# A change to a kernel

A Trainium2 kernel in Tile for eight cores. Each change is traced through the code before it is run; then its result is given, and at the end why.

## The inputs

From the reference program:

~~~python
D_MODEL = 1024
BATCH = 1
SEQ = 256
DEPTH = 2
POOL_WINDOWS = (2, 4, 8, 16)
POOL_GROUP_DIM = D_MODEL // 8
POOL_WIDTH = POOL_GROUP_DIM * len(POOL_WINDOWS)
ATTN_HEADS = 8
ATTN_HEAD_DIM = 64
ATTN_WIDTH = ATTN_HEADS * ATTN_HEAD_DIM
DILATED_BRANCHES = ((128, 1), (512, 4), (2048, 16))
ATTN_BLOCK = 128
EVEN_IN_WIDTH = POOL_WIDTH + 3 * ATTN_WIDTH
MIX_WIDTH = POOL_WIDTH + ATTN_WIDTH
SSM_EXPAND = 2
SSM_INNER = SSM_EXPAND * D_MODEL
SSM_HEAD_DIM = 64
SSM_HEADS = SSM_INNER // SSM_HEAD_DIM
SSM_GROUPS = 8
SSM_STATE = 128
SSM_CONV = 4
SSM_CHUNK = 128
SSM_CONV_DIM = SSM_INNER + 2 * SSM_GROUPS * SSM_STATE
SSM_IN_WIDTH = SSM_INNER + SSM_CONV_DIM + SSM_HEADS
PEER_HEADS = 8
PEER_N_KEYS = 128
PEER_N_EXPERTS = PEER_N_KEYS * PEER_N_KEYS
PEER_KEY_DIM = 256
PEER_HALF = PEER_KEY_DIM // 2
PEER_TOPK = 16
PEER_TOKEN_BLOCK = 128
PEER_V_SCALE = PEER_HEADS ** -0.5
N_EVEN = (DEPTH + 1) // 2
N_ODD = DEPTH // 2
EPS = 1e-6
~~~

The reference program's inputs, by name, type and shape, before any split over the cores:

~~~text
x: bfloat16 [1, 256, 1024]
attn_norm: bfloat16 [2, 1024]
ffn_norm: bfloat16 [2, 1024]
even_w_in: bfloat16 [1, 1024, 2048]
pool_w: bfloat16 [1, 4, 128, 128]
pool_scale: bfloat16 [1, 512]
q_gain: bfloat16 [1, 64]
k_gain: bfloat16 [1, 64]
even_w_out: bfloat16 [1, 1024, 1024]
ssm_w_in: bfloat16 [1, 1024, 6176]
conv_w: bfloat16 [1, 4, 4096]
conv_b: bfloat16 [1, 4096]
dt_bias: bfloat16 [1, 32]
a_log: bfloat16 [1, 32]
d_skip: bfloat16 [1, 32]
gate_gain: bfloat16 [1, 2048]
ssm_w_out: bfloat16 [1, 2048, 1024]
peer_w_q: bfloat16 [2, 1024, 2048]
peer_sub_keys: bfloat16 [2, 2, 128, 128]
peer_u: bfloat16 [2, 16384, 1024]
peer_v: bfloat16 [2, 16384, 1024]
~~~

## The kernel

This version passes the check below. Parts that the changes do not touch are left out, as marked.

~~~python
import numpy as np
import ml_dtypes
from concourse import mybir
import concourse.bass as bass
AX = ("core_a", "core_b", "hbm")
BF = mybir.dt.bfloat16
FH = mybir.dt.float16
F32 = mybir.dt.float32
I32 = mybir.dt.int32
OP = mybir.AluOpType
ACT = mybir.ActivationFunctionType
ALL = [list(range(8))]
EPS = 1e-6
ENGS = {mybir.EngineType.PE, mybir.EngineType.Activation, mybir.EngineType.DVE, mybir.EngineType.Pool, mybir.EngineType.SP}
DBG = None
def input_shard_spec():
    return {
        "pool_w": (None, ("core_a", "core_b"), "hbm", None),
        "pool_scale": (None, ("core_a", "core_b")),
        "dt_bias": (None, AX),
        "a_log": (None, AX),
        "d_skip": (None, AX),
# ... lines 23 to 67 left out
def kernel(tc, ins, outs):
    nc = tc.nc
    V, A, P, T, SP = nc.vector, nc.scalar, nc.gpsimd, nc.tensor, nc.sync
# ... lines 71 to 75 left out
    with ExitStack() as es:
# ... lines 77 to 80 left out
        def acc(shape=(128, 512), dt=F32):
            return psA.tile(list(shape), dt, name="acc", tag="acc")
        def mmt(shape=(128, 512), dt=F32):
            return psB.tile(list(shape), dt, name="mmt", tag="mmt")
# ... lines 85 to 88 left out
        rA = [pr.tile([128, 1024], FH, name=f"rA{i}") for i in range(4)]
        rH = [[pr.tile([128, 8, 128], FH, name=f"rH{i}{a}") for a in range(2)] for i in range(3)]
        rO = [pr.tile([128, 1024], BF, name=f"rO{i}") for i in range(2)]
        rI = [pr.tile([128, 48], FH, name=f"rI{i}") for i in range(4)]
        rG = [pr.tile([128, 8, 256], FH, name=f"rG{i}") for i in range(2)]
        shared = rA + rH[0] + rH[1] + rH[2] + rO + rI + rG
        cc = es.enter_context(tc.collective(replica_groups=ALL, shared_outs=[t[:] for t in shared], sems=40))
        semi = iter(cc.sems)
        trig = {}
        SYNC = mybir.DependencyInfo(mybir.DependencyClass.Sync, mybir.DependencyReason.DATA)
        def xfer(name, dst, src, **kw):
            s = next(semi)
            inc = cc.remote_dma_broadcast_einops(dst, src, remote_sem=s, **kw)
            trig[name] = cc.last_trigger
            cc.wait_inc(s, inc, acquire=[dst])
        def gate(dma, name):
            if name:
                t = trig[name] if isinstance(name, str) else name
                tc.add_manual_dep(dma.ins, getattr(t, "ins", t).name, SYNC, reason="dma turn")
        es.enter_context(tc.manual_schedule(engines=ENGS))
        def phase(name):
            cm = tc.sbuf_pool(name=name, bufs=1, reuse_waits="tile")
            return cm, cm.__enter__()
        m0cm, m0 = phase("m0")
        g3 = pw.tile([128, 3, 8], BF, name="g3")
        gA0 = m0.tile([128, 8], BF, name="gA0")
        ct = pw.tile([128, 384 + 768 + 256], mybir.dt.uint16, name="ct")
        idt = pw.tile([128, 128], mybir.dt.uint16, name="idt")
        xt = [m0.tile([128, 1024], BF, name=f"xt{a}") for a in range(2)]
# ... lines 118 to 122 left out
        w0 = m0.tile([128, 8, 4, 64], BF, name="w0")
# ... lines 124 to 127 left out
        vrB = pw.tile([32, 128], BF, name="vrB")
# ... lines 129 to 142 left out
        ht = m0.tile([128, 1152], mybir.dt.uint16, name="ht")
# ... lines 144 to 146 left out
        pwt = m0.tile([64, 128], BF, name="pwt")
        SP.dma_start(out=pwt[:], in_=ins["pool_w"][0, 0])
        wo_g = m0.tile([128, 1024], BF, name="wo_g")
        SP.dma_start(out=wo_g[:], in_=ins["even_w_out"][0, bass.ds((pid // 2) * 128, 128), :])
        wo_h = m0.tile([128, 1024], BF, name="wo_h")
        SP.dma_start(out=wo_h[64:128, :], in_=ins["even_w_out"][0, bass.ds(pid * 64 + 512, 64), :])
        xo = m0.tile([32, 1024], BF, name="xo")
        for a in range(2):
            SP.dma_start(out=xo[a * 16:(a + 1) * 16, :], in_=ins["x"][0, bass.ds(pid * 16 + a * 128, 16), :])
        u_tiles = {}
        u_next = {0: 0, 1: 0}
        u_pe = set()
        UT = {}
        VV = {}
        lands = {}
        def load_u(layer, j0, n, g, land=None, dve=True):
            t = None
            if land is not None:
                t = lands.get((layer, land))
                if t is None:
                    t = lands[layer, land] = puv.tile([128, 4, 1024], BF, name=f"v{land}", tag=f"v{land}")
            off = (j0 - 6) % 4
            for i in range(0, n, 2):
                if land is None:
                    t = pu.tile([128, 2, 1024], BF, name="un", tag="un")
                o = off + i if land is not None else 0
                gi = g[i // 2] if isinstance(g, list) else g
                if dve:
                    src = ins["peer_u"][layer, (j0 + i) * 128:(j0 + i + 2) * 128].rearrange("(e p) (b c) -> b p e c", p=32, b=4)
                    for b in range(4):
                        gate(SP.dma_start(out=t[32 * b:32 * b + 32, o:o + 2].rearrange("p j (e c) -> p (j e) c", e=4), in_=src[b]), gi)
                else:
                    src = ins["peer_u"][layer].rearrange("(j p) d -> p j d", p=128)
                    gate(SP.dma_start(out=t[:, o:o + 2], in_=src[:, j0 + i:j0 + i + 2]), gi)
                for q in range(2):
                    u_tiles[layer, j0 + i + q] = (t, o + q)
        def load_v(layer, q, g):
            src = ins["peer_v"][layer].rearrange("(j p) d -> p j d", p=128)
            v_ = puv.tile([128, 4, 1024], BF, name=f"v{q}", tag=f"v{q}")
            gate(SP.dma_start(out=v_[:], in_=src[:, 4 * q:4 * q + 4]), g)
            VV[layer, q] = v_
        pend = []
        def fill_pe(layer, n):
            for _ in range(n):
                j = u_next[layer]
                if j >= 16:
                    return
                u_next[layer] += 1
                if j % 4 == 0:
                    UT[layer, j // 4] = puv.tile([128, 4, 8, 128], BF, name=f"ut{j // 4}", tag=f"ut{j // 4}")
                pt = psT.tile([128, 8, 128], BF, name="pt", tag="pt")
                un, uj = u_tiles[layer, j]
                uv = un[:, uj].rearrange("e (p k) -> e k p", k=8)
                for k in range(8):
                    T.transpose(pt[:, k], uv[:, k], identb)
                u_pe.add((layer, j))
                pend.append((UT[layer, j // 4][:, j % 4], pt))
        def fill_dve(layer, n):
            for _ in range(n):
                j = u_next[layer]
                u_next[layer] += 1
                if j % 4 == 0:
                    UT[layer, j // 4] = puv.tile([128, 4, 8, 128], BF, name=f"ut{j // 4}", tag=f"ut{j // 4}")
                un, uj = u_tiles[layer, j]
                src = un[:, uj].bitcast(F32).rearrange("p (e i q) -> p q e i", e=4, q=4)
                V.transpose(UT[layer, j // 4][:, j % 4].rearrange("p k e -> p (k e)").bitcast(F32).rearrange("p (q e i) -> p q e i", q=4, e=4), src)
        def ut(layer, j, k):
            t = UT[layer, j // 4][:, j % 4]
            if (layer, j) in u_pe:
                return t[:, k]
            return t.rearrange("p k e -> p (k e)").rearrange("p (q e h) -> p q h e", q=4, h=2)[:, k // 2, k % 2]
        def fill_ev(eng):
            for e in eng:
                if not pend:
                    return
                dst, pt = pend.pop(0)
                if e == "A":
                    A.copy(dst, pt[:])
                else:
                    V.tensor_copy(dst, pt[:])
        def fill(layer, n, eng="AV"):
            for i in range(n):
                fill_pe(layer, 1)
                fill_ev(eng[i % len(eng)])
        wqs = [pw.tile([128, 8, 256], BF, name="wq0", tag="wq")]
        kr = pw.tile([128, 4, 128], BF, name="kr")
        SP.dma_start(out=wqs[0][:], in_=ins["peer_w_q"][0].rearrange("(p k) e -> p k e", k=8))
        SP.dma_start(out=kr[:], in_=ins["peer_sub_keys"].rearrange("l i k e -> k (l i) e"))
        load_u(0, 0, 6, "", dve=False)
        vr2 = pw.tile([32, 128], BF, name="vr2")
        V.memset(vr2[:], 0.0)
        wx = pw.tile([128, 8, 512], BF, name="wx")
        wz = pw.tile([128, 8, 260], BF, name="wz")
        wso = pw.tile([128, 2, 1024], BF, name="wso")
        hp = pw.tile([128, 3, 4], BF, name="hp")
        wsrc = ins["ssm_w_in"][0].rearrange("(p k) e -> p k e", k=8)
        def load_ssm_small():
            for i, nm in enumerate(("dt_bias", "a_log", "d_skip")):
                SP.dma_start(out=hp[:, i], in_=ins[nm][:, :].to_broadcast([128, 4]))
            for s in range(4):
                off = pid * 256 + s * 128 if s < 2 else pid * 128 + (2048 if s == 2 else 3072)
                SP.dma_start(out=vr2[4 * s:4 * s + 4, :], in_=ins["conv_w"][0, :, bass.ds(off, 128)])
                SP.dma_start(out=vr2[16 + s:17 + s, :], in_=ins["conv_b"][:, bass.ds(off, 128)])
            SP.dma_start(out=vr2[20:22, :], in_=ins["gate_gain"].rearrange("o (k p) -> (o k) p", p=128))
        def load_ssm_in(i, g):
            if i == 0:
                gate(SP.dma_start(out=wz[:, :, 256:260], in_=wsrc[:, :, bass.ds(pid * 4 + 6144, 4)]), g)
                gate(SP.dma_start(out=wx[:, :, 256:384], in_=wsrc[:, :, bass.ds(pid * 128 + 4096, 128)]), g)
            elif i == 1:
                gate(SP.dma_start(out=wx[:, :, 384:512], in_=wsrc[:, :, bass.ds(pid * 128 + 5120, 128)]), g)
            elif i == 2:
                gate(SP.dma_start(out=wx[:, :, 0:256], in_=wsrc[:, :, bass.ds(pid * 256 + 2048, 256)]), g)
            else:
                gate(SP.dma_start(out=wz[:, :, 0:256], in_=wsrc[:, :, bass.ds(pid * 256, 256)]), g)
        def load_wso(g):
            gate(SP.dma_start(out=wso[:], in_=ins["ssm_w_out"][0].rearrange("(c p) d -> p c d", p=128)), g)
        def load_wq1(g):
            wqs.append(pw.tile([128, 8, 256], BF, name="wq1", tag="wq"))
            gate(SP.dma_start(out=wqs[1][:], in_=ins["peer_w_q"][1].rearrange("(p k) e -> p k e", k=8)), g)
        wz0 = m0.tile([128, 512], BF, name="wz0")
        V.memset(wz0[:], 0.0)
        def warm(n, late=False):
            wps = acc()
            for _ in range(n):
                T.matmul(wps[:], ones16 if late else wz0[:, 0:128], c16[:, 0:4].rearrange("p c f -> p (c f)") if late else wz0[:], start=True, stop=True)
        warm(7)
        epsc = pw.tile([128, 1], F32, name="epsc")
        V.memset(epsc[:], EPS)
        ssq = m0.tile([128, 2], F32, name="ssq")
        junk = m0.tile([128, 1024], BF, name="junk")
        xg = m0.tile([128, 2, 8, 128], FH, name="xg")
        rx = m0.tile([128, 2], F32, name="rx")
        kk = m0.tile([128, 2, 64], F32, name="kk")
        lnx = m0.tile([128, 2], F32, name="lnx")
        gAf = m0.tile([128, 8], F32, name="gAf")
# ... lines 282 to 297 left out
        av = m0.tile([128, 2, 2, 64], FH, name="av")
        qkn = m0.tile([128, 2, 2, 64], FH, name="qkn")
        sq2 = m0.tile([128, 4], F32, name="sq2")
        lq = m0.tile([128, 4], F32, name="lq")
        rq = m0.tile([128, 4], F32, name="rq")
        rqx = m0.tile([128, 4], F32, name="rqx")
        junk2 = m0.tile([128, 64], BF, name="junk2")
        junk3 = m0.tile([128, 64], BF, name="junk3")
        vt = pw.tile([128, 32], F32, name="vt")
        gq = pw.tile([64, 1], F32, name="gq")
# ... lines 308 to 320 left out
        pwT = m0.tile([128, 64], FH, name="pwT")
        wcat = m0.tile([128, 1024], FH, name="wcat")
        P.tensor_copy(wcat[64:128, :], wo_h[64:128, :])
        qT = m0.tile([64, 256], FH, name="qT")
        kT = m0.tile([64, 256], FH, name="kT")
# ... lines 326 to 338 left out
        warm(2)
        T.matmul(wps2[0][:], pwT[:], wo_g[:, 0:512], start=True, stop=True)
        A.copy(wcat[0:64, 0:512], wps2[0][:])
        for a in range(2):
            V.tensor_tensor(qkn[:, a], prj[a][:, 1:3], rqx[:, 2 * a:2 * a + 2].unsqueeze(2).to_broadcast([128, 2, 64]), op=OP.mult)
            for i in range(2):
                T.transpose(pqk[:, i, a * 128:(a + 1) * 128], qkn[:, a, i], ident)
        T.matmul(wps2[1][:], pwT[:], wo_g[:, 512:1024], start=True, stop=True)
        V.tensor_scalar_mul(qT[:], pqk[:, 0], gq[:, 0:1])
        A.copy(kT[:], pqk[:, 1])
# ... lines 349 to 351 left out
        sc = [acc((128, 128)), acc((128, 256))]
        T.matmul(sc[0][:], qT[:, 0:128], kT[:, 0:128], start=True, stop=True)
        T.matmul(sc[1][:], qT[:, 128:256], kT[:], start=True, stop=True)
        catp = acc((128, 256))
        T.matmul(catp[0:64, :], av[:, 0, 0], pm[:, 0:256], start=True, stop=False)
        T.matmul(catp[0:64, 128:256], av[:, 1, 0], pm[:, 256:384], start=False, stop=True)
        warm(2)
        sb = [m0.tile([128, 128], F32, name="sb0"), m0.tile([128, 256], F32, name="sb1")]
        mx = m0.tile([128, 2], F32, name="mx")
        nmx = m0.tile([128, 2], F32, name="nmx")
        pr_t = [m0.tile([128, 128], FH, name="pr0"), m0.tile([128, 256], FH, name="pr1")]
        lsum = m0.tile([128, 2], F32, name="lsum")
        rl = m0.tile([128, 2], F32, name="rl")
        dg = m0.tile([128, 2, 128], FH, name="dg")
        pTp = [acc((128, 128)), acc((128, 256))]
        pT = [m0.tile([128, 128], FH, name="pT0"), m0.tile([128, 256], FH, name="pT1")]
        catT = [m0.tile([128, 128], FH, name=f"catT{a}") for a in range(2)]
        def soft_max(a):
            V.tensor_reduce(mx[:, a:a + 1], sb[a][:], axis=mybir.AxisListType.X, op=OP.max)
            V.tensor_scalar_mul(nmx[:, a:a + 1], mx[:, a:a + 1], -1.0)
            A.activation(pr_t[a][:], sb[a][:], ACT.Exp, bias=nmx[:, a:a + 1], accum_out=lsum[:, a:a + 1])
        def soft_norm(a):
            V.reciprocal(rl[:, a:a + 1], lsum[:, a:a + 1])
            V.tensor_scalar_mul(dg[:, a], ident, rl[:, a:a + 1])
            for b in range(a + 1):
                T.matmul(pTp[a][:, b * 128:(b + 1) * 128], pr_t[a][:, b * 128:(b + 1) * 128], dg[:, a], start=True, stop=True)
            A.copy(pT[a][:], pTp[a][:])
        def soft_out(a):
            for b in range(a + 1):
                T.matmul(catp[64:128, a * 128:(a + 1) * 128], av[:, b, 1], pT[a][:, b * 128:(b + 1) * 128], start=(b == 0), stop=(b == a))
            V.tensor_copy(catT[a][:], catp[:, a * 128:(a + 1) * 128])
        kTs = pw.tile([128, 4, 128], BF, name="kTs")
# ... lines 384 to 397 left out
        A.activation(pr_t[1][:], sb[1][:], ACT.Exp, bias=nmx[:, 1:2], accum_out=lsum[:, 1:2])
        T.matmul(pTp[0][:], pr_t[0][:], dg[:, 0], start=True, stop=True)
        A.copy(pT[0][:], pTp[0][:])
        warm(1)
        V.reciprocal(rl[:, 1:2], lsum[:, 1:2])
        V.tensor_scalar_mul(dg[:, 1], ident, rl[:, 1:2])
        def cat(a):
            for b in range(a + 1):
                T.matmul(catp[64:128, a * 128:(a + 1) * 128], av[:, b, 1], pT[a][:, b * 128:(b + 1) * 128], start=(b == 0), stop=(b == a))
        cat(0)
        V.tensor_copy(catT[0][:], catp[:, 0:128])
        for b in range(2):
            T.matmul(pTp[1][:, b * 128:(b + 1) * 128], pr_t[1][:, b * 128:(b + 1) * 128], dg[:, 1], start=True, stop=True)
        A.copy(pT[1][:], pTp[1][:])
        A.copy(kTs[:], kps[:])
        def send_half(name, ps2, rcv):
            sn = pn.tile([128, 1024], FH, name="sn", tag="sn")
            V.tensor_copy(sn[:, 0:512], ps2[0][:])
            A.copy(sn[:, 512:1024], ps2[1][:])
            xfer(name, rcv[:], sn[:], rearrange="R (S i) f -> S (R i) f")
        gn = pw.tile([128, 3, 8], F32, name="gn")
        h = [pw.tile([128, 8, 16], F32, name=f"h{a}") for a in range(2)]
        fill_pe(0, 1)
        for a in range(2):
            ps2 = [acc(), acc()]
            for hf in range(2):
                mm_half = T.matmul(ps2[hf][:], catT[a][:], wcat[:, hf * 512:(hf + 1) * 512], start=True, stop=True)
            if a == 0:
                cat(1)
# ... lines 427 to 432 left out
            if a == 0:
                V.tensor_copy(catT[1][:], catp[:, 128:256])
        load_u(0, 6, 2, mm_half, land=0, dve=False)
        V.tensor_copy(gn[:], g3[:])
        for a in range(2):
            V.tensor_copy(h[a][:], hps[:, 0:256].rearrange("p (k t) -> p k t", k=8)[:, :, a * 16:(a + 1) * 16])
        fill_ev("A")
        m0cm.__exit__(None, None, None)
        pk_ = es.enter_context(tc.sbuf_pool(name="pk_", bufs=1, reuse_waits="tile"))
        def reduce_half(a, rcv):
            ps = mmt((128, 8, 16))
            rv = rcv[:].rearrange("t (p k) -> t k p", k=8)
            for k in range(8):
                T.matmul(ps[:, k], rv[:, k], sel, start=True, stop=True)
            V.tensor_tensor(h[a][:], ps[:], h[a][:], op=OP.add)
        def rsqrt_dve(*jobs):
            w = [[pn.tile([128, n], dt, name=f"{nm}{n}") for nm, dt in (("nv", F32), ("nyi", I32), ("ntt", F32))] for _, _, n, _ in jobs]
            for (v, yi, tt), (dst, ssum, n, scale) in zip(w, jobs):
                V.tensor_scalar(v[:], ssum, scale, EPS, op0=OP.mult, op1=OP.add)
            for v, yi, tt in w:
                V.tensor_scalar(yi[:], v[:].bitcast(I32), -0.5, float(0x5F3759DF), op0=OP.mult, op1=OP.add)
            for it in range(2):
                for v, yi, tt in w:
                    V.tensor_tensor(tt[:], yi[:].bitcast(F32), yi[:].bitcast(F32), op=OP.mult)
                for v, yi, tt in w:
                    V.scalar_tensor_tensor(tt[:], tt[:], -0.5, v[:], op0=OP.mult, op1=OP.mult)
                for (v, yi, tt), (dst, ssum, n, scale) in zip(w, jobs):
                    V.scalar_tensor_tensor(dst if it == 1 else yi[:].bitcast(F32), tt[:], 1.5, yi[:].bitcast(F32), op0=OP.add, op1=OP.mult)
        def rn_a(a, rcv, goff):
            reduce_half(a, rcv)
            sq = pn.tile([128, 8, 16], BF, name="sq")
            A.activation(sq[:], h[a][:], ACT.Square)
            g = gn[:, goff]
            hg = pn.tile([128, 8, 16], F32, name="hg")
            V.tensor_tensor(hg[:], h[a][:], g.unsqueeze(2).to_broadcast([128, 8, 16]), op=OP.mult)
            return sq, hg
        def rn_ss(st):
            sq, hg = st
            ps = mmt((128, 16))
            for k in range(8):
                T.matmul(ps[:], onesb, sq[:, k], start=(k == 0), stop=(k == 7))
            rr = pn.tile([128, 16], F32, name="rr")
            return rr, ps
        def rn_gather(name, hg, rr, dst):
            hn = pn.tile([128, 8, 16], FH, name="hn")
            trig["e" + name] = V.tensor_tensor(hn[:], hg[:], rr[:].unsqueeze(1).to_broadcast([128, 8, 16]), op=OP.mult)
            xfer(name, dst[:], hn[:].rearrange("p k t -> p (k t)"), repeat="R p f -> S p R f")
        def rn_b(name, st, dst, newton=False):
            rr, ps = rn_ss(st)
            if newton:
                rsqrt_dve((rr[:], ps[:], 16, 1.0 / 1024))
            else:
                lr = pn.tile([128, 16], F32, name="lr")
                A.activation(lr[:], ps[:], ACT.Ln, scale=1.0 / 1024, bias=epsc[:])
                A.activation(rr[:], lr[:], ACT.Exp, scale=-0.5)
            rn_gather(name, st[1], rr, dst)
        def evr(t):
            return t[:].rearrange("p r (k i) -> p k r i", k=8)
        act = {}
        def front_q(layer, a, eng="V"):
            ev = evr(rH[0 if layer == 0 else 2][a])
            qTs = pk_.tile([128, 2, 128], FH, name=f"qTs{a}", tag=f"qTs{a}")
            ps = mmt((128, 2, 8, 16))
            for hf in range(2):
                for k in range(8):
                    T.matmul(ps[:, hf], wqs[layer][:, k, hf * 128:(hf + 1) * 128], ev[:, k], start=(k == 0), stop=(k == 7))
            A.copy(qTs[:, 0], ps[:, 0].rearrange("p r i -> p (r i)"))
            (A.copy if eng == "A" else V.tensor_copy)(qTs[:, 1], ps[:, 1].rearrange("p r i -> p (r i)"))
            return qTs
        def front_s(layer, qTs):
            s_ps = acc((128, 2, 128))
            for hf in range(2):
                T.matmul(s_ps[:, hf], qTs[:, hf], kTs[:, layer * 2 + hf], start=True, stop=True)
            return s_ps
        def pt_tile(shape, dt, name):
            return pk_.tile(shape, dt, name=name, tag=name)
        def topk_g(sc_ps, sfx):
            tv = pt_tile([128, 2, 16], F32, "tv" + sfx)
            se = pt_tile([128, 2, 128], I32, "se" + sfx)
            V.scalar_tensor_tensor(se[:], sc_ps[:].bitcast(I32), -128,
                                   ioi.unsqueeze(1).to_broadcast([128, 2, 128]), op0=OP.bitwise_and, op1=OP.bitwise_or)
            yield
            for l in range(2):
                V.max(tv[:, l, 0:8], se[:, l].bitcast(F32))
            yield
            for l in range(2):
                V.match_replace(se[:, l].bitcast(F32), tv[:, l, 0:8], se[:, l].bitcast(F32), -3.0e38)
            yield
            for l in range(2):
                V.max(tv[:, l, 8:16], se[:, l].bitcast(F32))
            yield
            span = pt_tile([128, 2], F32, "span" + sfx)
            V.tensor_tensor(span[:], tv[:, :, 0], tv[:, :, 15], op=OP.subtract)
            dd = pt_tile([128, 2, 16], F32, "dd" + sfx)
            V.tensor_tensor(dd[:], tv[:], tv[:, :, 0:1].to_broadcast([128, 2, 16]), op=OP.subtract)
            yield
            inv = pt_tile([128, 1], F32, "inv" + sfx)
            V.tensor_tensor(inv[:], span[:, 0:1], span[:, 1:2], op=OP.min)
            ti = pt_tile([128, 2, 16], I32, "ti" + sfx)
            tvi = tv[:].bitcast(I32)
            V.tensor_scalar(ti[:, 0], tvi[:, 0], 127, 7, op0=OP.bitwise_and, op1=OP.logical_shift_left)
            yield
            V.tensor_scalar(inv[:], inv[:], 1e-25, 1.0 / 32768, op0=OP.max, op1=OP.mult)
            V.tensor_scalar(ti[:, 1], tvi[:, 1], 127, None, op0=OP.bitwise_and)
            yield
            scl = pt_tile([128, 1], F32, "scl" + sfx)
            V.reciprocal(scl[:], inv[:])
            yield
            qi = pt_tile([128, 2, 16], I32, "qi" + sfx)
            V.tensor_scalar(dd[:], dd[:], scl[:], -40960.0, op0=OP.mult, op1=OP.max)
            yield
            V.tensor_scalar(qi[:], dd[:], 65000.0, None, op0=OP.add)
            yield
            pk = pt_tile([128, 2, 16], I32, "pk" + sfx)
            V.scalar_tensor_tensor(pk[:], qi[:], 14, ti[:], op0=OP.logical_shift_left, op1=OP.bitwise_or)
            cd = pt_tile([128, 60], I32, "cd" + sfx)
            o = 0
            for (a0, na, b0, nb) in ((0, 1, 0, 16), (1, 15, 0, 1), (1, 3, 1, 7), (4, 4, 1, 2)):
# ... lines 551 to 553 left out
                o += na * nb
            yield "cand"
            bt = pt_tile([128, 16], F32, "bt" + sfx)
            cr = pt_tile([128, 60], F32, "cr" + sfx)
            V.max(bt[:, 0:8], cd[:].bitcast(F32))
            yield
            V.match_replace(cr[:], bt[:, 0:8], cd[:].bitcast(F32), 0.0)
            yield
            V.max(bt[:, 8:16], cr[:])
            yield
            bti = bt[:].bitcast(I32)
            ix = pt_tile([128, 3, 16], I32, "ix" + sfx)
            V.tensor_scalar(ix[:, 2], bti, 14, None, op0=OP.logical_shift_right)
            V.tensor_scalar(ix[:, 0], bti, 7, 127, op0=OP.logical_shift_right, op1=OP.bitwise_and)
            yield
            qs = pt_tile([128, 16], F32, "qs" + sfx)
            V.tensor_scalar(qs[:], ix[:, 2], -130000.0, 0.5, op0=OP.add, op1=OP.mult)
# ... lines 571 to 581 left out
            V.reciprocal(dn[:], dn[:])
            yield
            ee = pt_tile([128, 16], F32, "ee" + sfx)
            zz = pt_tile([128, 1], F32, "zz" + sfx)
            V.scalar_tensor_tensor(ee[:], th[:], 1.0, dn[:], op0=OP.add, op1=OP.mult, accum_out=zz[:])
            yield
            V.reciprocal(zz[:], zz[:])
            yield
            V.tensor_scalar_mul(sidx[:, 2], ee[:], zz[:])
            yield
        topk_out = {}
        def run(g, upto=None, n=None):
            for x in g:
                if x and x == upto:
                    return
                if n is not None:
                    n -= 1
                    if n <= 0:
                        return
        def send_idx(layer, a, sidx):
            ip = mmt((16, 3, 128), FH)
            for q in range(3):
                T.transpose(ip[:, q], topk_out[sidx][:, q], ident)
            si = pt_tile([16, 8, 3, 16], FH, f"si{a}")
            V.tensor_copy(si[:].rearrange("k s q i -> k q s i"), ip[:].rearrange("k q (s i) -> k q s i", s=8))
            xfer(f"idx{layer}{a}", rI[layer * 2 + a][:], si[:].rearrange("k s q i -> k s (q i)"), rearrange="R k S f -> S (R k) f")
        def act_group(layer, a, g):
            list(act_gen(layer, a, g))
        def act_gen(layer, a, g):
            if a not in act:
                act[a] = pk_.tile([128, 16, 128], FH, name=f"act{a}", tag=f"act{a}")
            ev = evr(rH[0 if layer == 0 else 2][a])
            ps = acc((128, 4, 128))
            for jj in range(4):
                if jj == 2:
                    yield
                for k in range(8):
                    T.matmul(ps[:, jj].rearrange("p (r i) -> p r i", r=8), ut(layer, 4 * g + jj, k),
                             ev[:, k], start=(k == 0), stop=(k == 7))
            A.activation(act[a][:, 4 * g:4 * g + 4], ps[:], ACT.Gelu)
            yield
        def onehots_g(layer, a, out):
            idx = rI[layer * 2 + a][:].rearrange("p (q g u) -> p q g u", q=3, u=2)
            oh1 = pk_.tile([128, 8, 128, 2], FH, name="oh1", tag="oh1")
            oh2 = pk_.tile([128, 8, 128, 2], FH, name="oh2", tag="oh2")
            gs = pk_.tile([128, 8, 16, 16], FH, name=f"gs{a}", tag=f"gs{a}")
            out += [oh1, oh2, gs]
            for gh in range(2):
                sl = slice(4 * gh, 4 * gh + 4)
                iob = io2.unsqueeze(1).to_broadcast([128, 4, 128, 2])
                def bc(q):
                    return idx[:, q, sl].unsqueeze(2).to_broadcast([128, 4, 128, 2])
                V.tensor_tensor(oh2[:, sl], iob, bc(1), op=OP.is_equal)
                yield
                V.tensor_tensor(oh1[:, sl], iob, bc(0), op=OP.is_equal)
                yield
                V.tensor_tensor(oh1[:, sl], oh1[:, sl], bc(2), op=OP.mult)
                yield "half"
        def onehots(layer, a):
            out = []
            list(onehots_g(layer, a, out))
            return out
        def gate_mm(ohs, q, eng):
            oh1, oh2, gs = ohs
            ps = mmt((128, 4, 128))
            for t in range(4):
                tt = q * 4 + t
                T.matmul(ps[:, t], oh2[:, tt // 2, :, tt % 2], oh1[:, tt // 2, :, tt % 2], start=True, stop=True)
            dst = gs[:, :, :, q * 4:q * 4 + 4].rearrange("p s j t -> p (s j) t")
            if eng == "A":
                A.copy(dst, ps[:].rearrange("p t e -> p e t"))
            else:
                V.tensor_copy(dst, ps[:].rearrange("p t e -> p e t"))
        def send_gates(layer, a, ohs):
            xfer(f"gate{layer}{a}", rG[a][:], ohs[2][:].rearrange("p s j t -> p s (j t)"), rearrange="R p S f -> S p R f")
        def apply_gates(a):
            gv = rG[a][:].rearrange("p r (j t) -> p j r t", j=16)
            for j0, n in ((12, 4), (0, 4), (4, 8)):
                av_ = act[a][:, j0:j0 + n].rearrange("p j (r t) -> p j r t", r=8)
                V.tensor_tensor(av_, av_, gv[:, j0:j0 + n], op=OP.mult)
        VORD = [12, 13, 14, 15, 0, 1, 2, 3, 4, 5, 6, 7, 8, 9, 10, 11]
        def experts(layer, a, hf, js, st):
            if hf not in st:
                st[hf] = acc()
            for j in [VORD[i] for i in js]:
                T.matmul(st[hf][:], act[a][:, j], VV[layer, j // 4][:, j % 4, hf * 512:(hf + 1) * 512],
                         start=(j == VORD[0]), stop=(j == VORD[15]))
        def send_experts(layer, a, hf, st):
            sn = pn.tile([128, 512], FH, name="snv", tag="snv")
            trig[f"e{layer}{a}{hf}"] = V.tensor_copy(sn[:, 0:256], st[hf][:, 0:256])
            A.copy(sn[:, 256:512], st[hf][:, 256:512])
            xfer(f"ffn{layer}{a}{hf}", rA[2 + a][:, hf * 512:(hf + 1) * 512], sn[:], rearrange="R (S i) f -> S (R i) f")
        r0 = rn_a(0, rA[0], 0)
        fill_ev("V")
        warm(2, True)
        fill_pe(0, 1)
        rr0, ps0 = rn_ss(r0)
        lr = pn.tile([128, 16], F32, name="lr")
        A.activation(lr[:], ps0[:], ACT.Ln, scale=1.0 / 1024, bias=epsc[:])
        A.activation(rr0[:], lr[:], ACT.Exp, scale=-0.5)
        r1 = rn_a(1, rA[1], 0)
        rn_gather("ag00", r0[1], rr0, rH[0][0])
        fill_pe(0, 1)
        fill_ev("V")
        warm(1, True)
        rn_b("ag01", r1, rH[0][1])
        warm(2, True)
        fill_pe(0, 1)
        fill_ev("VV")
        warm(1, True)
        load_u(0, 8, 2, "ag01", land=0, dve=False)
        load_u(0, 10, 4, "ag01", land=1)
        load_u(0, 14, 2, "ag01", land=2)
        load_v(0, 3, "ag01")
        A.preload_act_table_set("gelu_and_others")
        fill(0, 1, "V")
        q0 = front_q(0, 0, "A")
        s0 = front_s(0, q0)
        g0 = topk_g(s0, "a")
        run(g0, n=4)
        fill_pe(0, 1)
        q1 = front_q(0, 1, "A")
        fill_ev("A")
        ag = act_gen(0, 0, 0)
        next(ag)
        s1 = front_s(0, q1)
        g1 = topk_g(s1, "b")
        run(g0, "cand")
        fill(0, 1, "A")
        next(ag)
        run(g1, n=4)
        run(g0)
        act_group(0, 0, 1)
        run(g1, "cand")
        fill_pe(0, 2)
        send_idx(0, 0, "a")
        fill_ev("AA")
        act_group(0, 1, 0)
        fill_dve(0, 2)
        o0 = []
        og = onehots_g(0, 0, o0)
        for _ in range(6):
            run(og, n=1)
            run(g1, n=2)
        run(g1)
        act_group(0, 1, 1)
        load_v(0, 0, "idx00")
        load_v(0, 1, "idx00")
        act_group(0, 0, 2)
        gate_mm(o0, 0, "A")
        gate_mm(o0, 1, "A")
        send_idx(0, 1, "b")
        ag = act_gen(0, 1, 2)
        next(ag)
        gate_mm(o0, 2, "A")
        gate_mm(o0, 3, "A")
        send_gates(0, 0, o0)
        next(ag)
        fill_dve(0, 4)
        o1 = []
        og = onehots_g(0, 1, o1)
        run(og, "half")
        load_v(0, 2, "gate00")
        load_ssm_small()
        load_u(1, 0, 4, "gate00")
        act_group(0, 0, 3)
        act_group(0, 1, 3)
        A.preload_act_table_set("natural_log_exp_and_others")
        apply_gates(0)
        run(og)
        st = {}
        experts(0, 0, 0, range(2), st)
        gate_mm(o1, 0, "A")
        gate_mm(o1, 1, "A")
        experts(0, 0, 0, range(2, 6), st)
        gate_mm(o1, 2, "A")
        gate_mm(o1, 3, "A")
        send_gates(0, 1, o1)
        load_ssm_in(0, "gate01")
        experts(0, 0, 0, range(6, 16), st)
        apply_gates(1)
        send_experts(0, 0, 0, st)
        fill_dve(1, 4)
        load_ssm_in(1, "e000")
        experts(0, 0, 1, range(16), st)
        send_experts(0, 0, 1, st)
        load_ssm_in(2, "e001")
        vt2_ps = mmt((128, 32), BF)
        T.transpose(vt2_ps[:], vr2[:], identb[0:32, 0:32])
        vt2 = pw.tile([128, 32], F32, name="vt2")
        V.tensor_copy(vt2[:], vt2_ps[:])
        hpf = pw.tile([128, 3, 4], F32, name="hpf")
        V.tensor_copy(hpf[:], hp[:])
        dcol = pw.tile([128, 2], F32, name="dcol")
        for hh in range(4):
            V.tensor_scalar_mul(dcol[(hh % 2) * 64:(hh % 2) * 64 + 64, hh // 2:hh // 2 + 1], hpf[(hh % 2) * 64:(hh % 2) * 64 + 64, 2, hh:hh + 1], 0.5)
        an = pw.tile([128, 4], F32, name="an")
        A.activation(an[:], hpf[:, 1], ACT.Exp)
        id4 = pw.tile([4, 4], F32, name="id4")
        V.tensor_copy(id4[:], identb[0:4, 0:4])
        m1cm, m1 = phase("m1")
        cdiag = m1.tile([128, 20, 128], BF, name="cdiag")
        def make_cdiag(lo, hi):
            for i in range(lo, hi):
                P.tensor_scalar(cdiag[:, i], identb, vt2[:, i:i + 1], 1.0, op0=OP.mult, op1=OP.mult)
        make_cdiag(0, 10)
        xp = m1.tile([128, 4, 260], FH, name="xp")
        V.memset(xp[:, :, 0:3], 0.0)
        xc = m1.tile([128, 4, 256], FH, name="xc")
        st = {}
        experts(0, 1, 0, range(16), st)
        send_experts(0, 1, 0, st)
        make_cdiag(10, 20)
        r0 = rn_a(0, rA[2], 2)
        experts(0, 1, 1, range(4), st)
        rn_b("ag10", r0, rH[1][0])
        load_ssm_in(3, "eag10")
        experts(0, 1, 1, range(4, 16), st)
        send_experts(0, 1, 1, st)
        load_wso("e011")
        load_u(1, 4, 2, "e011")
        S = [{}, {}]
        def flat(ps):
            return ps[:].rearrange("p c r i -> p c (r i)")
        def silu2(name, src):
            e = m1.tile([128, 2, 128], F32, name=name, tag=name[:2])
            A.activation(e[:], src, ACT.Tanh, scale=0.5)
            return e
        def conv(a, c0):
            cv = mmt((128, 2, 128))
            o = a * 128
            for c in range(c0, c0 + 2):
                for j in range(4):
                    T.matmul(cv[:, c - c0], cdiag[:, c * 4 + j], xp[:, c, j + o:j + o + 128], start=(j == 0), stop=False)
                T.matmul(cv[:, c - c0], cdiag[:, 16 + c], ones16, start=False, stop=True)
            return cv
        def proj(a, w, c0):
            ev = evr(rH[1][a])
            ps = acc((128, 2, 8, 16))
            for c in range(2):
                for k in range(8):
                    T.matmul(ps[:, c], w[:, k, (c0 + c) * 128:(c0 + c + 1) * 128], ev[:, k], start=(k == 0), stop=(k == 7))
            return ps
        def ssm_bc(a):
            ev = evr(rH[1][a])
            o = a * 128
            s_ = S[a]
            dps = mmt((4, 8, 16))
            for k in range(8):
                T.matmul(dps[:], wz[:, k, 256:260], ev[:, k], start=(k == 0), stop=(k == 7))
            bc_ps = proj(a, wx, 2)
            dts = m1.tile([4, 128], F32, name=f"dts{a}")
            V.tensor_copy(dts[:], dps[:].rearrange("p r i -> p (r i)"))
            V.tensor_copy(xp[:, 2:4, 3 + o:131 + o], flat(bc_ps))
            dtp = mmt((128, 4))
            T.transpose(dtp[:], dts[:], id4[:])
            dtr = m1.tile([128, 4], F32, name=f"dtr{a}")
            V.tensor_tensor(dtr[:], dtp[:], hpf[:, 0], op=OP.add)
            ab = m1.tile([128, 4], F32, name=f"ab{a}")
            V.scalar_tensor_tensor(ab[:], dtr[:], -1.0, dtr[:], op0=OP.mult, op1=OP.max)
            A.activation(ab[:], ab[:], ACT.Exp, scale=-1.0)
            if a == 0:
                A.activation(ab[:], ab[:], ACT.Ln, bias=1.0)
            s_.update(dtr=dtr, ab=ab)
        def ssm_ln(a):
            u = S[a]["ab"]
            y = m1.tile([128, 4], F32, name=f"ly{a}")
            e = m1.tile([128, 4], F32, name=f"le{a}")
            S[a]["ab"] = y
            V.tensor_scalar(e[:], u[:], -0.30685, 1.0, op0=OP.mult, op1=OP.add)
            V.tensor_tensor(y[:], e[:], u[:], op=OP.mult)
            for _ in range(2):
                A.activation(e[:], y[:], ACT.Exp, scale=-1.0)
                yield
                V.scalar_tensor_tensor(e[:], u[:], 1.0, e[:], op0=OP.add, op1=OP.mult)
                V.scalar_tensor_tensor(y[:], e[:], -1.0, y[:], op0=OP.add, op1=OP.add)
            yield
        def ssm_dt(a):
            s_ = S[a]
            dt_t = m1.tile([128, 4], F32, name=f"dt_t{a}")
            V.scalar_tensor_tensor(dt_t[:], s_["dtr"][:], 0.0, s_["ab"][:], op0=OP.max, op1=OP.add)
            ndA = m1.tile([128, 4], FH, name=f"ndA{a}")
            V.tensor_tensor(ndA[:], dt_t[:], an[:], op=OP.mult)
            dA = m1.tile([128, 4], FH, name=f"dA{a}")
            V.tensor_scalar_mul(dA[:], ndA[:], -1.0)
            s_.update(dt=dt_t, dA=dA, ndA=ndA)
        def ssm_x(a):
            o = a * 128
            x_ps = proj(a, wx, 0)
            V.tensor_copy(xp[:, 0:2, 3 + o:131 + o], flat(x_ps))
        def ssm_z(a):
            S[a]["z"] = proj(a, wz, 0)
        def ssm_conv(a, c0):
            o = a * 128
            cv = conv(a, c0)
            sg = silu2(f"e{'x' if c0 == 0 else 'b'}{a}", cv[:])
            V.scalar_tensor_tensor(xc[:, c0:c0 + 2, o:o + 128], sg[:], 1.0, cv[:], op0=OP.add, op1=OP.mult)
        def ssm_dec(a):
            s_ = S[a]
            dec = m1.tile([128, 4, a + 1, 128], FH, name=f"dec{a}")
            for s in range(a, -1, -1):
                d_ps = acc((128, 4, 128))
                for hh in range(4):
                    b1 = s_["dA"][:, hh:hh + 1].to_broadcast([128, 128])
                    if s < a:
                        b0 = S[0]["dA"][:, hh:hh + 1].to_broadcast([128, 128])
                        T.matmul(d_ps[:, hh], b0, ones16, start=(hh == 0), stop=False)
                    T.matmul(d_ps[:, hh], b1, tri, start=(s == a and hh == 0), stop=False)
                T.matmul(d_ps[:], tri, S[s]["ndA"][:].unsqueeze(2).to_broadcast([128, 4, 128]), start=False, stop=(s < a))
                if s == a:
                    T.matmul(d_ps[:], identb, maskneg.unsqueeze(1).to_broadcast([128, 4, 128]), start=False, stop=True)
                A.activation(dec[:, :, s], d_ps[:], ACT.Exp)
            s_["dec"] = dec
        def ssm_zg(a):
            s_ = S[a]
            s_["zt"] = silu2(f"ez{a}", flat(s_["z"]))
        def ssm_zm(a):
            s_ = S[a]
            zg = s_["zg"] = s_["zt"]
            V.scalar_tensor_tensor(zg[:], zg[:], 1.0, flat(s_["z"]), op0=OP.add, op1=OP.mult)
        def ssm_mid(a):
            s_ = S[a]
            o = a * 128
            cb_ps = mmt((128, a + 1, 128))
            for s in range(a + 1):
                T.matmul(cb_ps[:, s], xc[:, 2, s * 128:(s + 1) * 128], xc[:, 3, o:o + 128], start=True, stop=True)
            xT_ps = mmt((128, 4, 64), FH)
            for c in range(2):
                T.transpose(xT_ps[:, 2 * c:2 * c + 2].rearrange("p h e -> p (h e)"), xc[:, c, o:o + 128], ident)
            dec = s_["dec"]
            cb = m1.tile([128, (a + 1) * 128], FH, name=f"cb{a}")
            V.tensor_scalar_mul(cb[:], cb_ps[:].rearrange("p s l -> p (s l)"), 0.25)
            xdt = m1.tile([128, 4, 64], FH, name=f"xdt{a}")
            V.scalar_tensor_tensor(xdt[:], xT_ps[:], 0.5, s_["dt"][:].unsqueeze(2).to_broadcast([128, 4, 64]), op0=OP.mult, op1=OP.mult)
            s_["xdt"] = xdt
            df = dec[:].rearrange("p h s l -> p h (s l)")
            V.tensor_tensor(df, df, cb[:].unsqueeze(1).to_broadcast([128, 4, (a + 1) * 128]), op=OP.mult)
        def ssm_y(a):
            s_ = S[a]
            y_ps = acc((128, 2, 128))
            for hh in range(4):
                yh = y_ps[(hh % 2) * 64:(hh % 2) * 64 + 64, hh // 2]
                for s in range(a + 1):
                    T.matmul(yh, S[s]["xdt"][:, hh], s_["dec"][:, hh, s], start=(s == 0), stop=(s == a))
            s_["y"] = y_ps
        def ssm_gate(a):
            s_ = S[a]
            o = a * 128
            y_ps = s_["y"]
            y1 = m1.tile([128, 2, 128], F32, name=f"y1{a}")
            ysq = m1.tile([128, 2, 128], BF, name=f"ysq{a}")
            for c in range(2):
                V.scalar_tensor_tensor(y1[:, c], xc[:, c, o:o + 128], dcol[:, c:c + 1], y_ps[:, c], op0=OP.mult, op1=OP.add)
            V.scalar_tensor_tensor(y1[:], y1[:], 0.5, s_["zg"][:], op0=OP.mult, op1=OP.mult)
            s_.update(y1=y1, ysq=ysq)
        def ssm_sq(a):
            s_ = S[a]
            A.activation(s_["ysq"][:], s_["y1"][:], ACT.Square)
        def ssm_yt(a):
            s_ = S[a]
            yT = s_["yT"] = m1.tile([128, 2, 128], FH, name=f"yT{a}")
            for c in range(2):
                V.tensor_scalar_mul(yT[:, c], s_["y1"][:, c], vt2[:, 20 + c:21 + c])
        def ssm_ss(a):
            s_ = S[a]
            ss_ps = mmt((128, 1))
            for c in range(2):
                T.matmul(ss_ps[:], s_["ysq"][:, c], onesb[:, 0:1], start=(c == 0), stop=(c == 1))
            ry = s_["ry"] = m1.tile([128, 1], F32, name=f"ry{a}")
            return ry[:], ss_ps[:], 1, 1.0 / 256
        def ssm_out(a):
            s_ = S[a]
            yT, ry = s_["yT"], s_["ry"]
            ps2 = [acc(), acc()]
            for hf in range(2):
                for c in range(2):
                    T.matmul(ps2[hf][:], yT[:, c], wso[:, c, hf * 512:(hf + 1) * 512], start=(c == 0), stop=(c == 1))
            s_["o"] = ps2
        def ssm_send(a):
            ry, ps2 = S[a]["ry"], S[a]["o"]
            sn = pn.tile([128, 1024], FH, name="sn", tag="sn")
            V.tensor_scalar_mul(sn[:, 0:512], ps2[0][:], ry[:])
            A.activation(sn[:, 512:1024], ps2[1][:], ACT.Copy, scale=ry[:])
            xfer(f"mix1{a}", rA[a][:], sn[:], rearrange="R (S i) f -> S (R i) f")
        ssm_bc(0)
        r1 = rn_a(1, rA[3], 2)
        ssm_dt(0)
        ssm_x(0)
        rn_b("ag11", r1, rH[1][1])
        A.preload_act_table_set("exp_and_others")
        load_u(1, 6, 2, "eag11")
        load_u(1, 8, 2, "eag11")
        load_wq1("eag11")
        ssm_z(0)
        ssm_conv(0, 2)
        ssm_conv(0, 0)
        ssm_dec(0)
        ssm_zg(0)
        fill_dve(1, 2)
        load_u(1, 10, 2, "ag11")
        ssm_bc(1)
        ln1 = ssm_ln(1)
        next(ln1)
        ssm_mid(0)
        ssm_x(1)
        next(ln1)
        ssm_y(0)
        ssm_zm(0)
        next(ln1)
        ssm_dt(1)
        ssm_gate(0)
        ssm_conv(1, 2)
        ssm_sq(0)
        ssm_yt(0)
        ssm_conv(1, 0)
        ssm_z(1)
        rsqrt_dve(ssm_ss(0))
        ssm_dec(1)
        ssm_zg(1)
        ssm_mid(1)
        ssm_out(0)
        ssm_send(0)
        fill_dve(1, 2)
        load_u(1, 12, 2, "mix10")
        A.preload_act_table_set("gelu_and_others")
        ssm_y(1)
        ssm_zm(1)
        ssm_gate(1)
        ssm_sq(1)
        r0 = rn_a(0, rA[0], 1)
        ssm_yt(1)
        rr0, rps = rn_ss(r0)
        rsqrt_dve((rr0[:], rps[:], 16, 1.0 / 1024), ssm_ss(1))
        rn_gather("ag20", r0[1], rr0, rH[2][0])
        load_u(1, 14, 2, "ag20")
        load_v(1, 3, "ag20")
        ssm_out(1)
        ssm_send(1)
        fill_dve(1, 4)
        m1cm.__exit__(None, None, None)
        act.clear()
        load_v(1, 0, "mix11")
        q0 = front_q(1, 0)
        s0 = front_s(1, q0)
        act_group(1, 0, 0)
        g0 = topk_g(s0, "a")
        run(g0, "cand")
        act_group(1, 0, 1)
        fill_dve(1, 4)
        r1 = rn_a(1, rA[1], 1)
        rn_b("ag21", r1, rH[2][1], newton=True)
        run(g0, "best")
        load_v(1, 1, "ag21")
        act_group(1, 0, 2)
        act_group(1, 0, 3)
        run(g0)
        q1 = front_q(1, 1, "A")
        s1 = front_s(1, q1)
        send_idx(1, 0, "a")
        load_v(1, 2, "idx10")
        act_group(1, 1, 0)
        g1 = topk_g(s1, "b")
        run(g1, n=4)
        o0 = onehots(1, 0)
        run(g1, "cand")
        act_group(1, 1, 1)
        gate_mm(o0, 0, "A")
        gate_mm(o0, 1, "A")
        run(g1, "best")
        ag = act_gen(1, 1, 2)
        next(ag)
        gate_mm(o0, 2, "A")
        gate_mm(o0, 3, "A")
        send_gates(1, 0, o0)
        next(ag)
        run(g1)
        act_group(1, 1, 3)
        apply_gates(0)
        st = {}
        experts(1, 0, 0, range(2), st)
        send_idx(1, 1, "b")
        o1 = onehots(1, 1)
        experts(1, 0, 0, range(2, 16), st)
        gate_mm(o1, 0, "A")
        gate_mm(o1, 1, "A")
        experts(1, 0, 1, range(2), st)
        gate_mm(o1, 2, "A")
        gate_mm(o1, 3, "A")
        send_gates(1, 1, o1)
        send_experts(1, 0, 0, st)
        experts(1, 0, 1, range(2, 16), st)
        apply_gates(1)
        send_experts(1, 0, 1, st)
        def final_begin(a):
            hi = pn.tile([128, 8, 16], BF, name="hhi")
            V.tensor_copy(hi[:], h[a][:])
            lo = pn.tile([128, 8, 16], BF, name="hlo")
            V.tensor_tensor(lo[:], h[a][:], hi[:], op=OP.subtract)
            return hi, lo
        def final_sum(a, hf, hl):
            ps = acc((16, 512))
            pv = ps[:].rearrange("t (p k) -> t k p", k=8)
            for k in range(8):
                T.matmul(pv[:, k], hl[0][:, k], identb[:, 64 * hf:64 * hf + 64], start=(k == 0), stop=False)
                T.matmul(pv[:, k], hl[1][:, k], identb[:, 64 * hf:64 * hf + 64], start=False, stop=False)
            T.matmul(ps[:], sel, rA[2 + a][:, hf * 512:(hf + 1) * 512], start=False, stop=True)
            return ps
        def final_send(a, ps2):
            ob = pn.tile([16, 1024], BF, name="ob")
            V.tensor_copy(ob[:, 0:512], ps2[0][:])
            A.copy(ob[:, 512:1024], ps2[1][:])
            xfer(f"out{a}", rO[a][:], ob[:], repeat="R p f -> S (R p) f")
            SP.dma_start(out=out[0, a * 128:(a + 1) * 128], in_=rO[a][:])
        hl = [final_begin(0), final_begin(1)]
        st = {}
        experts(1, 1, 0, range(16), st)
        send_experts(1, 1, 0, st)
        experts(1, 1, 1, range(16), st)
        send_experts(1, 1, 1, st)
        final_send(0, [final_sum(0, 0, hl[0]), final_sum(0, 1, hl[0])])
        final_send(1, [final_sum(1, 0, hl[1]), final_sum(1, 1, hl[1])])
~~~

## The check

Each version is built for the chip and then run in the instruction-level simulator with its race detector on. The run must end, and the outputs must be finite and agree with the reference within bounds. A version can fail by a data race, a semaphore race, a deadlock, NaN or inf, wrong values, a read of memory that it has not written, or a refusal by the build. The simulator fills memory that was never written with NaN and refuses most reads of bytes that still belong to an earlier tile. Tile gives a tile its slot at its first write; tiles of one tag take their slots in the order in which the code first writes them, while other ready work may be reordered; a deadlock over slots is found when the kernel is built.

## Change 1, to the kernel above

~~~diff
--- before.py
+++ after.py
@@ -165,7 +165,7 @@
                 t = lands.get((layer, land))
                 if t is None:
                     t = lands[layer, land] = puv.tile([128, 4, 1024], BF, name=f"v{land}", tag=f"v{land}")
-            off = (j0 - 6) % 4
+            off = (j0 - 6) % 4 if layer == 0 else j0 % 4
             for i in range(0, n, 2):
                 if land is None:
                     t = pu.tile([128, 2, 1024], BF, name="un", tag="un")
@@ -445,19 +445,26 @@
             for k in range(8):
                 T.matmul(ps[:, k], rv[:, k], sel, start=True, stop=True)
             V.tensor_tensor(h[a][:], ps[:], h[a][:], op=OP.add)
-        def rsqrt_dve(*jobs):
+        def rsqrt_g(*jobs):
             w = [[pn.tile([128, n], dt, name=f"{nm}{n}") for nm, dt in (("nv", F32), ("nyi", I32), ("ntt", F32))] for _, _, n, _ in jobs]
             for (v, yi, tt), (dst, ssum, n, scale) in zip(w, jobs):
                 V.tensor_scalar(v[:], ssum, scale, EPS, op0=OP.mult, op1=OP.add)
+            yield
             for v, yi, tt in w:
                 V.tensor_scalar(yi[:], v[:].bitcast(I32), -0.5, float(0x5F3759DF), op0=OP.mult, op1=OP.add)
+            yield
             for it in range(2):
                 for v, yi, tt in w:
                     V.tensor_tensor(tt[:], yi[:].bitcast(F32), yi[:].bitcast(F32), op=OP.mult)
+                yield
                 for v, yi, tt in w:
                     V.scalar_tensor_tensor(tt[:], tt[:], -0.5, v[:], op0=OP.mult, op1=OP.mult)
+                yield
                 for (v, yi, tt), (dst, ssum, n, scale) in zip(w, jobs):
                     V.scalar_tensor_tensor(dst if it == 1 else yi[:].bitcast(F32), tt[:], 1.5, yi[:].bitcast(F32), op0=OP.add, op1=OP.mult)
+                yield
+        def rsqrt_dve(*jobs):
+            list(rsqrt_g(*jobs))
         def rn_a(a, rcv, goff):
             reduce_half(a, rcv)
             sq = pn.tile([128, 8, 16], BF, name="sq")
@@ -689,8 +696,8 @@
         fill_pe(0, 1)
         fill_ev("VV")
         warm(1, True)
-        load_u(0, 8, 2, "ag01", land=0, dve=False)
-        load_u(0, 10, 4, "ag01", land=1)
+        load_u(0, 8, 2, "ag01", dve=False)
+        load_u(0, 10, 4, "ag01")
         load_u(0, 14, 2, "ag01", land=2)
         load_v(0, 3, "ag01")
         A.preload_act_table_set("gelu_and_others")
@@ -766,6 +773,7 @@
         experts(0, 0, 1, range(16), st)
         send_experts(0, 0, 1, st)
         load_ssm_in(2, "e001")
+        load_u(1, 4, 2, "e001")
         vt2_ps = mmt((128, 32), BF)
         T.transpose(vt2_ps[:], vr2[:], identb[0:32, 0:32])
         vt2 = pw.tile([128, 32], F32, name="vt2")
@@ -798,8 +806,8 @@
         load_ssm_in(3, "eag10")
         experts(0, 1, 1, range(4, 16), st)
         send_experts(0, 1, 1, st)
+        fill_dve(1, 2)
         load_wso("e011")
-        load_u(1, 4, 2, "e011")
         S = [{}, {}]
         def flat(ps):
             return ps[:].rearrange("p c r i -> p c (r i)")
@@ -977,8 +985,8 @@
         ssm_conv(0, 0)
         ssm_dec(0)
         ssm_zg(0)
-        fill_dve(1, 2)
         load_u(1, 10, 2, "ag11")
+        load_u(1, 12, 4, "ag11", land=3)
         ssm_bc(1)
         ln1 = ssm_ln(1)
         next(ln1)
@@ -1001,8 +1009,6 @@
         ssm_mid(1)
         ssm_out(0)
         ssm_send(0)
-        fill_dve(1, 2)
-        load_u(1, 12, 2, "mix10")
         A.preload_act_table_set("gelu_and_others")
         ssm_y(1)
         ssm_zm(1)
@@ -1013,64 +1019,74 @@
         rr0, rps = rn_ss(r0)
         rsqrt_dve((rr0[:], rps[:], 16, 1.0 / 1024), ssm_ss(1))
         rn_gather("ag20", r0[1], rr0, rH[2][0])
-        load_u(1, 14, 2, "ag20")
-        load_v(1, 3, "ag20")
+        load_v(1, 0, "ag20")
+        fill_dve(1, 2)
         ssm_out(1)
         ssm_send(1)
         fill_dve(1, 4)
         m1cm.__exit__(None, None, None)
         act.clear()
-        load_v(1, 0, "mix11")
+        load_v(1, 1, "mix11")
         q0 = front_q(1, 0)
         s0 = front_s(1, q0)
+        g0 = topk_g(s0, "a")
         act_group(1, 0, 0)
-        g0 = topk_g(s0, "a")
-        run(g0, "cand")
-        act_group(1, 0, 1)
-        fill_dve(1, 4)
+        run(g0, n=4)
         r1 = rn_a(1, rA[1], 1)
-        rn_b("ag21", r1, rH[2][1], newton=True)
-        run(g0, "best")
-        load_v(1, 1, "ag21")
+        ag = act_gen(1, 0, 1)
+        next(ag)
+        run(g0, n=3)
+        rr1, rps = rn_ss(r1)
+        next(ag)
+        for _ in rsqrt_g((rr1[:], rps[:], 16, 1.0 / 1024)):
+            run(g0, n=1)
+        rn_gather("ag21", r1[1], rr1, rH[2][1])
+        load_v(1, 2, "ag21")
+        run(g0)
         act_group(1, 0, 2)
-        act_group(1, 0, 3)
-        run(g0)
+        fill_dve(1, 2)
         q1 = front_q(1, 1, "A")
+        send_idx(1, 0, "a")
+        load_v(1, 3, "idx10")
+        ag = act_gen(1, 0, 3)
+        next(ag)
         s1 = front_s(1, q1)
-        send_idx(1, 0, "a")
-        load_v(1, 2, "idx10")
-        act_group(1, 1, 0)
+        next(ag)
         g1 = topk_g(s1, "b")
         run(g1, n=4)
-        o0 = onehots(1, 0)
-        run(g1, "cand")
-        act_group(1, 1, 1)
+        o0 = []
+        og = onehots_g(1, 0, o0)
+        for _ in range(6):
+            run(og, n=1)
+            run(g1, n=2)
+        run(g1)
+        act_group(1, 1, 0)
         gate_mm(o0, 0, "A")
         gate_mm(o0, 1, "A")
-        run(g1, "best")
-        ag = act_gen(1, 1, 2)
-        next(ag)
+        act_group(1, 1, 1)
         gate_mm(o0, 2, "A")
         gate_mm(o0, 3, "A")
         send_gates(1, 0, o0)
-        next(ag)
-        run(g1)
+        send_idx(1, 1, "b")
+        o1 = []
+        og = onehots_g(1, 1, o1)
+        run(og, "half")
+        act_group(1, 1, 2)
         act_group(1, 1, 3)
         apply_gates(0)
         st = {}
+        run(og)
         experts(1, 0, 0, range(2), st)
-        send_idx(1, 1, "b")
-        o1 = onehots(1, 1)
-        experts(1, 0, 0, range(2, 16), st)
         gate_mm(o1, 0, "A")
         gate_mm(o1, 1, "A")
-        experts(1, 0, 1, range(2), st)
+        experts(1, 0, 0, range(2, 6), st)
         gate_mm(o1, 2, "A")
         gate_mm(o1, 3, "A")
         send_gates(1, 1, o1)
+        experts(1, 0, 0, range(6, 16), st)
+        apply_gates(1)
         send_experts(1, 0, 0, st)
-        experts(1, 0, 1, range(2, 16), st)
-        apply_gates(1)
+        experts(1, 0, 1, range(16), st)
         send_experts(1, 0, 1, st)
         def final_begin(a):
             hi = pn.tile([128, 8, 16], BF, name="hhi")
~~~

### Trace

1. The hunks, in order.
 - `load_u`: `off` becomes `j0 % 4` for layer 1 and stays `(j0 - 6) % 4` for layer 0. It only matters for landed tiles (tags `v0`..`v3` in `puv`).
 - `rsqrt_dve` is split into the generator `rsqrt_g` and a wrapper that drains it; tags `nv*`, `nyi*`, `ntt*`.
 - Layer 0: `load_u(0, 8, 2)` and `load_u(0, 10, 4)` go to tag `un` instead of `v0` and `v1`.
 - `load_u(1, 4, 2)` moves earlier, gated on `"e001"`.
 - `fill_dve(1, 2)` is added after `send_experts(0, 1, 1, st)`.
 - `fill_dve(1, 2)` after `ssm_zg(0)` is removed; `load_u(1, 12, 4, "ag11", land=3)` is added (tag `v3`).
 - `fill_dve(1, 2)` and `load_u(1, 12, 2)` after `ssm_send(0)` are removed.
 - The tail: `load_u(1, 14, 2)` goes, `load_v(1, q)` is reordered, one `fill_dve(1, 2)` is added before `ssm_out(1)`, `fill_dve(1, 4)` is removed, another `fill_dve(1, 2)` is added, and top-k, one-hots, gates and experts are interleaved anew.

2. Offsets. `load_u(1, 12, 4, land=3)` gives `off = 0`, so i = 0 writes slots 0:2 and i = 2 writes 2:4 of the `v3` tile. `u_tiles` maps j = 12..15 to slots 0..3. Layer 0 `load_u(0, 6, 2, land=0)` gives off 0, and `load_u(0, 14, 2, land=2)` gives 8 % 4 = 0. All stay inside a `[128, 4, 1024]` tile.

3. Does `un` pressure deadlock the SP queue? Layer 0 now makes six `un` tiles: j = 0-1, 2-3, 4-5, 8-9, 10-11, 12-13. The depth of `pu` is left out. With three slots, the sixth would wait for the transposes of j = 4 and 5, issued at `fill(0, 1, "V")` and `fill_pe(0, 1)` around `front_s(0, q0)`. These PE instructions need `rH[0][0]`, `wqs[0]` and tiles loaded earlier, nothing from behind the waiting load. Layer 1's j = 0-3 would reuse the slots of j = 8-11, consumed by the PE fills and the first `fill_dve(0, 2)`; j = 4-5 would reuse 12-13, consumed by `fill_dve(0, 4)`. No cycle appears at a depth of three, nor at more.

4. Layout of layer 0. Tiles loaded with `dve=False` are j = 0..9 and must be transposed on PE; j = 10..15 must go to DVE. Printed PE fills number nine (j = 0..8) up to `fill_dve(0, 2)`; some lines around the `ps2` loop are left out. The passing kernel fills layer 0 with the same calls, and the diff alters none of them or any `dve` flag, so the pairing is unchanged.

5. `v3` slot for the landed layer 1 tile. The earlier holder is `VV[0, 3]`, read for j = 12..15, which are `VORD[0..3]`. The last such read is `experts(0, 1, 1, range(4), st)`, before `rn_b("ag10", ...)`. The new load stands later, after `ssm_zg(0)`. The later `load_v(1, 3, "idx10")` takes `v3` again after the landed tile's readers, the DVE fills issued up to `act_group(1, 0, 2)`. Order of first writes is consistent.

6. Gate names. `"e001"` is set as `f"e{layer}{a}{hf}"` in `send_experts(0, 0, 1, st)`, just above its use. `"ag11"`, `"ag20"`, `"mix11"`, `"ag21"` and `"idx10"` are each set by an `xfer` before use. Closed.

7. `rsqrt_g`. It yields 1 + 1 + 3 + 3 = 8 times, the last after the write of `dst`, so the `for _ in rsqrt_g(...)` loop writes `rr1` completely before `rn_gather("ag21", ...)`. `ps` of `rn_ss` is read in the first segment. The interleaved `run(g0, n=1)` uses different tiles.

8. Generators in the tail. `onehots_g` yields six times; six `run(og, n=1)` finish it for o0. For o1, `run(og, "half")` stops at the third yield and `run(og)` ends it before the gate matmuls of o1. `run(g0)` precedes `send_idx(1, 0, "a")`, and `run(g1)` precedes `send_idx(1, 1, "b")`. The bodies of `topk_g` are partly left out, but each is drained.

9. Are all sixteen layer 1 blocks transposed, now that fills moved? `u_next[1]` starts at 0 and only `fill_pe` and `fill_dve` advance it.
 - Before: `fill_dve(1, 4)` after `send_experts(0, 0, 0, st)` → 4; after `ssm_zg(0)` +2 → 6; after `ssm_send(0)` +2 → 8; after `ssm_send(1)` +4 → 12; after `act_group(1, 0, 1)` +4 → 16.
 - After: +4 → 4 (j = 0..3); after `send_experts(0, 1, 1, st)` +2 → 6 (j = 4, 5); after `rn_gather("ag20", ...)` +2 → 8 (j = 6, 7); after `ssm_send(1)` +4 → 12 (j = 8..11); after `act_group(1, 0, 2)` +2 → 14 (j = 12, 13).
 The removed calls total 2 + 2 + 4 = 8 and the added ones 2 + 2 + 2 = 6. Two blocks are short.

10. Could left-out lines supply the other two? The omitted ranges end at 581, inside `topk_g`; the layer 1 phase from `fill_dve(1, 4)` on is printed whole, and the old count already reaches 16 without them. A hidden layer 1 fill before that point would make the old count exceed 16, and `u_tiles[1, 16]` does not exist. So none exists.

11. What reads j = 14 and 15? At j = 12, `UT[1, 3]` is made as a new `puv.tile([128, 4, 8, 128], ...)`, tag `ut3`. The fills write `[:, 0]` and `[:, 1]`. Then `ag = act_gen(1, 0, 3)` runs jj = 0, 1 before its first yield, and at the second `next(ag)` jj = 2, 3: `ut(layer, 4 * g + jj, k)` with 14 and 15. `(1, 14)` is not in `u_pe`, and `UT[layer, 3]` exists, so there is no KeyError; the matmul takes `t = UT[1, 3][:, 2]` as its stationary operand. Nothing has written those bytes under this tile: DMA put the source rows in the landed `v3` tile only. If `ut3` reuses its slot, the bytes last held layer 0's `UT[0, 3]`; otherwise they were never written. Either way the simulator refuses the read or finds NaN there.

12. Could anything else fail earlier? Groups 0 to 2 of both halves read j = 0..11, all filled before `act_group(1, 0, 0)`. Within the layer 1 loads, j = 6..11 are filled from `un` tiles loaded earlier. The PSUM order `s0`, `act_group`, `g0` reads `s0` at the first step of `run(g0, n=4)`, and the tail likewise reads `s1` at the first step of `run(g1, n=4)`. No earlier certain fault is found.

13. Weighing: step 9's shortfall holds on every schedule, since it is a count fixed at trace time. It leaves half of `UT[1, 3]` unwritten and read by `act_gen(1, 0, 3)`. A deadlock over the unseen `pu` depth is only possible. The forecast is a read of memory that this tile never wrote; NaN in an output would be the same fault seen later.

Verdict before the run: it reads memory that it has not written, or goes out of bounds (chance of passing: 3 in 100).

### Result

The version read memory that it had not written, or went out of bounds.

~~~text
concourse.bass_interp.WorkerFailure: Worker process crashed during simulation: 1 (exit code 1), 2 (exit code 1), 3 (exit code 1), 4 (exit code 1), 5 (exit code 1), 7 (exit code 1), 8 (exit code 1)
Worker 1 raised RuntimeError: Attempt to read data for sbuf tensor ut3_2043 (id: 275) accessed memory that's potentially conflicting with
- ut3_1032 (line 209, id: 157)
(The other workers' errors are in this exception's `raised`, and on stderr.)
~~~

## Trying a fix

Steps 9 and 11 found this fault. The message's `ut3_2043` is layer 1's `UT[1, 3]`, whose second half was never filled; `ut3_1032`, at line 209, is layer 0's `UT[0, 3]`, which still owns those bytes. The repair must supply blocks 14 and 15 before `act_gen(1, 0, 3)` reads them.

~~~diff
--- before.py
+++ after.py
@@ -1045,5 +1045,5 @@
         run(g0)
         act_group(1, 0, 2)
-        fill_dve(1, 2)
+        fill_dve(1, 4)
         q1 = front_q(1, 1, "A")
         send_idx(1, 0, "a")
~~~

The layer 1 fills become 4 + 2 + 2 + 4 + 4 = 16, so all of `UT[1, 3]` is written before `act_gen(1, 0, 3)`. The sources of blocks 14 and 15 are already in the landed tile, and both reads precede its successor in `v3`. No tile or space is added. What remains is a fault that the early stop hid, in the new tail order; none shows in the printed code. Chance of passing: 88 in 100.

The patched version passed the check.

The run confirms that four blocks at `fill_dve(1, 4)` after `act_group(1, 0, 2)` cure the fault in the simulator; the patched version was not run on a chip. It adds no order beyond the missing transposes and keeps every move of the change, giving up only the smaller fill at this place. Enlarging the fill after `ssm_send(1)` to six would also serve by the code, untried. The change's hunks passed together, so none is proven alone.

## Why change 1 failed

The case is decided by a rule stated in the check: most reads of bytes that still belong to an earlier tile are refused, this matmul's included. A new tile of a reused tag does not inherit its predecessor's data, so each block that a matmul takes must be written under the new tile. Before the change the fills covered all the blocks.

By the code a chip would be harmed too (not run): the matmuls would take layer 0's transposed rows, or whatever lies there, in place of the layer 1 `peer_u` rows of blocks 14 and 15.

The trace in hindsight. Steps 9 and 11 decided it, and both hold: the count of 14 and the reader `act_gen(1, 0, 3)`. Step 3 places two fills one call late: blocks 10 to 15 of layer 0 go to `fill_dve`, so ten PE fills are needed, and the tenth likely stands in the lines left out before `r0 = rn_a(0, rA[0], 0)`. Blocks 4 and 5 are then transposed at the `fill_pe(0, 1)` after `rn_b("ag01", r1, rH[0][1])` and at `fill(0, 1, "V")`; the step's conclusion does not turn on this. Step 4's label `j = 0..8` shares the miscount: with the tenth fill, the PE fills cover blocks 0 to 9. Step 5 speaks of fills up to `act_group(1, 0, 2)`, but the landed tile's only readers come from the `fill_dve` just after that call; its order against `load_v(1, 3, "idx10")` still holds. The message settles step 11's open alternative: the slot is reused from layer 0's `ut3` tile, and the checker refuses the read. Step 3 rested on the unseen depth of `pu`; the patched version builds and passes, so its slot order holds there, with the larger fill in place. Step 4 rested on left-out lines around the `ps2` loop and on the passing kernel's pairing; the patched version's pass supports it.

To carry over. When a change moves calls that advance a shared counter, such as `fill_dve` with `u_next`, add up the removed and the added counts and compare the running total with the highest block that each later reader takes.
